# Landing semaphores for the expert rows loaded by the tail stage

A Trainium2 kernel in raw Bass, reviewed for correctness before it was run.

## The reference

~~~python
import jax, jax.numpy as jnp
from jax import lax
import numpy as np
D_MODEL = 2048
BATCH = 1
SEQ = 256
DEPTH = 1
DEC_BATCH = 8
DEC_SEQ = 1
PAST_LEN = 1024
PAGE_SIZE = 128
M_HEADS = 4
M_DK = 256
M_DV = 256
M_CHUNK = 64
A_HEADS = 16
A_KV_HEADS = 4
A_HEAD_DIM = 64
A_GROUP = A_HEADS // A_KV_HEADS
WINDOW = 128
A_BLOCK = WINDOW
M_QK_W = M_HEADS * M_DK
M_V_W = M_HEADS * M_DV
A_Q_W = A_HEADS * A_HEAD_DIM
A_KV_W = A_KV_HEADS * A_HEAD_DIM
SPLIT_SIZES = (M_QK_W, M_QK_W, M_V_W, M_V_W, M_HEADS, M_HEADS, A_Q_W, A_KV_W, A_KV_W)
IN_COLS = 2 * M_QK_W + 2 * M_V_W + 2 * M_HEADS + A_Q_W + 2 * A_KV_W
MIX_WIDTH = M_V_W + A_Q_W
N_GROUPS = 4
EXPERTS_PER_GROUP = 8
N_EXPERTS = N_GROUPS * EXPERTS_PER_GROUP
TOP_K = 2
D_EXPERT = 512
MOE_BLOCK = 128
PLE_DIM = 256
EPS = 1e-6
kernel_name = 'hymba_mlstm_swa_hmoe_step'
def rmsnorm(x, g):
    xf = x.astype(jnp.float32)
    r = lax.rsqrt(jnp.mean(xf * xf, axis=-1, keepdims=True) + EPS)
    return (xf * r).astype(x.dtype) * g
def split_in(z):
    offs = np.cumsum(np.array(SPLIT_SIZES))[:-1].tolist()
    return jnp.split(z, offs, axis=-1)
def mlstm_prepare(mq, mk, mv, mi, mf, b_i, b_f):
    B, T = mq.shape[:2]
    f32 = jnp.float32
    q = mq.reshape(B, T, M_HEADS, M_DK).transpose(0, 2, 1, 3).astype(f32)
    k = mk.reshape(B, T, M_HEADS, M_DK).transpose(0, 2, 1, 3).astype(f32) * (M_DK ** -0.5)
    v = mv.reshape(B, T, M_HEADS, M_DV).transpose(0, 2, 1, 3).astype(f32)
    i_pre = (mi.astype(f32) + b_i.astype(f32)).transpose(0, 2, 1)
    logf = jax.nn.log_sigmoid(mf.astype(f32) + b_f.astype(f32)).transpose(0, 2, 1)
    return q, k, v, i_pre, logf
def mlstm_chunk(carry, inp):
    c0, n0, m0 = carry
    q, k, v, i_pre, logf = inp
    L = q.shape[2]
    F = jnp.cumsum(logf, axis=-1)
    a = i_pre - F
    m_t = F + jnp.maximum(m0[..., None], lax.cummax(a, axis=2))
    dec0 = jnp.exp(F + m0[..., None] - m_t)
    causal = jnp.tril(jnp.ones((L, L), dtype=bool))
    log_d = (F - m_t)[..., :, None] + a[..., None, :]
    d = jnp.exp(jnp.where(causal, log_d, -jnp.inf))
    w = jnp.einsum('bhtk,bhsk->bhts', q, k) * d
    num = jnp.einsum('bhts,bhsv->bhtv', w, v) + dec0[..., None] * jnp.einsum('bhvk,bhtk->bhtv', c0, q)
    den = jnp.sum(w, axis=-1) + dec0 * jnp.einsum('bhk,bhtk->bht', n0, q)
    h = num / jnp.maximum(jnp.abs(den), jnp.exp(-m_t))[..., None]
    m_end = m_t[..., -1]
    w_end = jnp.exp(F[..., -1:] + a - m_end[..., None])
    dec_end = jnp.exp(F[..., -1] + m0 - m_end)
    c1 = dec_end[..., None, None] * c0 + jnp.einsum('bhs,bhsv,bhsk->bhvk', w_end, v, k)
    n1 = dec_end[..., None] * n0 + jnp.einsum('bhs,bhsk->bhk', w_end, k)
    return (c1, n1, m_end), h
def mlstm_prompt(q, k, v, i_pre, logf):
    B, H, T, _ = q.shape
    nc = T // M_CHUNK
    def to_chunks(a):
        a = a.reshape((B, H, nc, M_CHUNK) + a.shape[3:])
        return jnp.moveaxis(a, 2, 0)
    f32 = jnp.float32
    carry0 = (jnp.zeros((B, H, M_DV, M_DK), f32), jnp.zeros((B, H, M_DK), f32), jnp.zeros((B, H), f32))
    carry, h = lax.scan(mlstm_chunk, carry0, tuple(to_chunks(a) for a in (q, k, v, i_pre, logf)))
    h = jnp.moveaxis(h, 0, 2).reshape(B, H, T, M_DV)
    return h, carry
def mlstm_out(h, mo, g_mh):
    B, H, T, _ = h.shape
    h = h.transpose(0, 2, 1, 3)
    h = h * lax.rsqrt(jnp.mean(h * h, axis=-1, keepdims=True) + EPS)
    h = h.reshape(B, T, M_V_W).astype(mo.dtype) * g_mh
    return h * jax.nn.sigmoid(mo)
def sink_attention(q, k, v, allowed, sinks):
    s = jnp.einsum('...thgd,...khd->...hgtk', q, k).astype(jnp.float32) * (A_HEAD_DIM ** -0.5)
    s = jnp.where(allowed, s, -jnp.inf)
    sink = sinks.astype(jnp.float32).reshape(A_KV_HEADS, A_GROUP, 1, 1)
    mx = jnp.maximum(jnp.max(s, axis=-1, keepdims=True), sink)
    e = jnp.exp(s - mx)
    p = e / (jnp.sum(e, axis=-1, keepdims=True) + jnp.exp(sink - mx))
    return jnp.einsum('...hgtk,...khd->...thgd', p.astype(v.dtype), v)
def swa_prompt(aq, ak, av, sinks):
    B, T, _ = aq.shape
    nb = T // A_BLOCK
    q = aq.reshape(B, nb, A_BLOCK, A_KV_HEADS, A_GROUP, A_HEAD_DIM)
    k = ak.reshape(B, nb, A_BLOCK, A_KV_HEADS, A_HEAD_DIM)
    v = av.reshape(B, nb, A_BLOCK, A_KV_HEADS, A_HEAD_DIM)
    pad = jnp.zeros_like(k[:, :1])
    k2 = jnp.concatenate([jnp.concatenate([pad, k[:, :-1]], axis=1), k], axis=2)
    v2 = jnp.concatenate([jnp.concatenate([pad, v[:, :-1]], axis=1), v], axis=2)
    blk = jnp.arange(nb)[:, None] * A_BLOCK
    qpos = blk + jnp.arange(A_BLOCK)[None, :]
    kpos = blk - A_BLOCK + jnp.arange(2 * A_BLOCK)[None, :]
    diff = qpos[:, :, None] - kpos[:, None, :]
    allowed = (diff >= 0) & (diff < WINDOW) & (kpos[:, None, :] >= 0)
    o = sink_attention(q, k2, v2, allowed[None, :, None, None], sinks)
    kf = ak.reshape(B, T, A_KV_HEADS, A_HEAD_DIM)
    vf = av.reshape(B, T, A_KV_HEADS, A_HEAD_DIM)
    return o.reshape(B, T, A_Q_W), kf[:, -WINDOW:], vf[:, -WINDOW:]
def swa_sample(aq, ak, av, buf_k, buf_v, sinks):
    B, T, _ = aq.shape
    q = aq.reshape(B, T, A_KV_HEADS, A_GROUP, A_HEAD_DIM)
    k_all = jnp.concatenate([buf_k.astype(ak.dtype), ak.reshape(B, T, A_KV_HEADS, A_HEAD_DIM)], axis=1)
    v_all = jnp.concatenate([buf_v.astype(av.dtype), av.reshape(B, T, A_KV_HEADS, A_HEAD_DIM)], axis=1)
    qpos = WINDOW + jnp.arange(T)
    kpos = jnp.arange(WINDOW + T)
    diff = qpos[:, None] - kpos[None, :]
    allowed = (diff >= 0) & (diff < WINDOW)
    o = sink_attention(q, k_all, v_all, allowed, sinks)
    return o.reshape(B, T, A_Q_W), k_all[:, -WINDOW:], v_all[:, -WINDOW:]
def token_mix(x, g_mix, w_in, b_igate, b_fgate, g_mh, attn_sinks, w_out, state):
    h = rmsnorm(x, g_mix)
    mq, mk, mv, mo, mi, mf, aq, ak, av = split_in(h @ w_in)
    q, k, v, ip, lf = mlstm_prepare(mq, mk, mv, mi, mf, b_igate, b_fgate)
    if state is None:
        h_m, (c, n, m) = mlstm_prompt(q, k, v, ip, lf)
        o_a, kw, vw = swa_prompt(aq, ak, av, attn_sinks)
    else:
        c0, n0, m0, kb, vb = state
        f32 = jnp.float32
        (c, n, m), h_m = mlstm_chunk((c0.astype(f32), n0.astype(f32), m0.astype(f32)), (q, k, v, ip, lf))
        o_a, kw, vw = swa_sample(aq, ak, av, kb, vb, attn_sinks)
    o_m = mlstm_out(h_m, mo, g_mh)
    y = x + jnp.concatenate([o_m, o_a], axis=-1) @ w_out
    dt = x.dtype
    return y, (c.astype(dt), n.astype(dt), m.astype(dt), kw, vw)
def hier_moe(h, w_router_g, b_router_g, w_router_e, b_router_e, w_gate, w_up, w_down):
    B, T, D = h.shape
    hf = h.reshape(B * T, D)
    n_tok = B * T
    f32 = jnp.float32
    hr = hf.astype(f32)
    g_logits = hr @ w_router_g.astype(f32) + b_router_g.astype(f32)
    g_probs = jax.nn.softmax(g_logits, axis=-1)
    g_idx = jnp.argmax(g_logits, axis=-1)
    g_w = jnp.take_along_axis(g_probs, g_idx[:, None], axis=-1)
    e_logits = (hr @ w_router_e.astype(f32) + b_router_e.astype(f32)).reshape(n_tok, N_GROUPS, EXPERTS_PER_GROUP)
    e_logits = jnp.take_along_axis(e_logits, g_idx[:, None, None], axis=1)[:, 0]
    top_l, top_i = lax.top_k(e_logits, TOP_K)
    weights = g_w * jax.nn.softmax(top_l, axis=-1)
    expert = g_idx[:, None] * EXPERTS_PER_GROUP + top_i
    n_assign = n_tok * TOP_K
    e_flat = expert.reshape(n_assign)
    tok_flat = jnp.arange(n_assign) // TOP_K
    order = jnp.argsort(e_flat)
    e_sorted = e_flat[order]
    tok_sorted = tok_flat[order]
    w_sorted = weights.reshape(n_assign)[order]
    counts = jnp.bincount(e_flat, length=N_EXPERTS)
    padded = ((counts + MOE_BLOCK - 1) // MOE_BLOCK) * MOE_BLOCK
    pad_end = jnp.cumsum(padded)
    pad_start = pad_end - padded
    start = jnp.cumsum(counts) - counts
    dest = pad_start[e_sorted] + (jnp.arange(n_assign) - start[e_sorted])
    n_rows = (-(-n_assign // MOE_BLOCK) + N_EXPERTS) * MOE_BLOCK
    n_blocks = n_rows // MOE_BLOCK
    x_pad = jnp.zeros((n_rows, D), h.dtype).at[dest].set(hf[tok_sorted])
    block_expert = jnp.minimum(jnp.searchsorted(pad_end, jnp.arange(n_blocks) * MOE_BLOCK, side='right'), N_EXPERTS - 1)
    def expert_block(args):
        xb, e = args
        return (jax.nn.silu(xb @ w_gate[e]) * (xb @ w_up[e])) @ w_down[e]
    y_pad = lax.map(expert_block, (x_pad.reshape(n_blocks, MOE_BLOCK, D), block_expert)).reshape(n_rows, D)
    y = y_pad[dest] * w_sorted[:, None].astype(h.dtype)
    out = jax.ops.segment_sum(y, tok_sorted, num_segments=n_tok)
    return out.reshape(B, T, D)
def channel_mix(x, p_i, g_ffn, w_router_g, b_router_g, w_router_e, b_router_e, w_gate, w_up, w_down,
                g_ple, w_ple_gate, w_ple_proj):
    x = x + hier_moe(rmsnorm(x, g_ffn), w_router_g, b_router_g, w_router_e, b_router_e, w_gate, w_up, w_down)
    gate = jax.nn.sigmoid(rmsnorm(x, g_ple) @ w_ple_gate)
    return x + gate * (p_i.astype(x.dtype) @ w_ple_proj)
def setup_inputs(seed: int = 0) -> dict:
    key = jax.random.key(seed)
    ks = jax.random.split(key, 32)
    f32 = jnp.float32
    def nrm(k, shape, scale):
        return jax.random.normal(k, shape, f32) * scale
    D = D_MODEL
    return {
        'x_prompt': nrm(ks[0], (BATCH, SEQ, D), 1.0),
        'x_sample': nrm(ks[1], (DEC_BATCH, DEC_SEQ, D), 1.0),
        'p_prompt': nrm(ks[2], (DEPTH, BATCH, SEQ, PLE_DIM), 1.0),
        'p_sample': nrm(ks[3], (DEPTH, DEC_BATCH, DEC_SEQ, PLE_DIM), 1.0),
        'state_mlstm_C': nrm(ks[4], (DEPTH, DEC_BATCH, M_HEADS, M_DV, M_DK), 0.1),
        'state_mlstm_n': nrm(ks[5], (DEPTH, DEC_BATCH, M_HEADS, M_DK), 0.5),
        'state_mlstm_m': nrm(ks[6], (DEPTH, DEC_BATCH, M_HEADS), 1.0),
        'state_swa_k': nrm(ks[7], (DEPTH, DEC_BATCH, WINDOW, A_KV_HEADS, A_HEAD_DIM), 1.0),
        'state_swa_v': nrm(ks[8], (DEPTH, DEC_BATCH, WINDOW, A_KV_HEADS, A_HEAD_DIM), 1.0),
        'g_mix': 1.0 + nrm(ks[9], (DEPTH, D), 0.05),
        'w_in': nrm(ks[10], (DEPTH, D, IN_COLS), D ** -0.5),
        'b_igate': nrm(ks[11], (DEPTH, M_HEADS), 0.1),
        'b_fgate': 3.0 + 3.0 * jax.random.uniform(ks[12], (DEPTH, M_HEADS), f32),
        'g_mh': 1.0 + nrm(ks[13], (DEPTH, M_V_W), 0.05),
        'attn_sinks': nrm(ks[14], (DEPTH, A_HEADS), 0.5),
        'w_out': nrm(ks[15], (DEPTH, MIX_WIDTH, D), MIX_WIDTH ** -0.5),
        'g_ffn': 1.0 + nrm(ks[16], (DEPTH, D), 0.05),
        'w_router_g': nrm(ks[17], (DEPTH, D, N_GROUPS), D ** -0.5),
        'b_router_g': nrm(ks[18], (DEPTH, N_GROUPS), 0.01),
        'w_router_e': nrm(ks[19], (DEPTH, D, N_EXPERTS), D ** -0.5),
        'b_router_e': nrm(ks[20], (DEPTH, N_EXPERTS), 0.01),
        'w_gate': nrm(ks[21], (DEPTH, N_EXPERTS, D, D_EXPERT), D ** -0.5),
        'w_up': nrm(ks[22], (DEPTH, N_EXPERTS, D, D_EXPERT), D ** -0.5),
        'w_down': nrm(ks[23], (DEPTH, N_EXPERTS, D_EXPERT, D), D_EXPERT ** -0.5),
        'g_ple': 1.0 + nrm(ks[24], (DEPTH, D), 0.05),
        'w_ple_gate': nrm(ks[25], (DEPTH, D, D), D ** -0.5),
        'w_ple_proj': nrm(ks[26], (DEPTH, PLE_DIM, D), PLE_DIM ** -0.5),
        'g_final': 1.0 + nrm(ks[27], (D,), 0.05),
    }
def reference(x_prompt, x_sample, p_prompt, p_sample, state_mlstm_C, state_mlstm_n, state_mlstm_m,
              state_swa_k, state_swa_v, g_mix, w_in, b_igate, b_fgate, g_mh, attn_sinks, w_out, g_ffn,
              w_router_g, b_router_g, w_router_e, b_router_e, w_gate, w_up, w_down, g_ple, w_ple_gate,
              w_ple_proj, g_final):
    xp, xs = x_prompt, x_sample
    sp = [[], [], [], [], []]
    ss = [[], [], [], [], []]
    for l in range(DEPTH):
        mix_w = (g_mix[l], w_in[l], b_igate[l], b_fgate[l], g_mh[l], attn_sinks[l], w_out[l])
        ch_w = (g_ffn[l], w_router_g[l], b_router_g[l], w_router_e[l], b_router_e[l], w_gate[l], w_up[l],
                w_down[l], g_ple[l], w_ple_gate[l], w_ple_proj[l])
        xp, st_p = token_mix(xp, *mix_w, None)
        xp = channel_mix(xp, p_prompt[l], *ch_w)
        st_in = (state_mlstm_C[l], state_mlstm_n[l], state_mlstm_m[l], state_swa_k[l], state_swa_v[l])
        xs, st_s = token_mix(xs, *mix_w, st_in)
        xs = channel_mix(xs, p_sample[l], *ch_w)
        for j in range(5):
            sp[j].append(st_p[j])
            ss[j].append(st_s[j])
    y_prompt = rmsnorm(xp, g_final)
    y_sample = rmsnorm(xs, g_final)
    return (y_prompt, y_sample,
            jnp.stack(sp[0]), jnp.stack(sp[1]), jnp.stack(sp[2]), jnp.stack(sp[3]), jnp.stack(sp[4]),
            jnp.stack(ss[0]), jnp.stack(ss[1]), jnp.stack(ss[2]), jnp.stack(ss[3]), jnp.stack(ss[4]))
_drawn_inputs = setup_inputs
def setup_inputs(seed=0):
    import zlib
    import numpy as np
    out = dict(_drawn_inputs(seed))
    spreads = {}
    factors = {'attn_sinks': 4.213, 'b_router_g': 3.329, 'b_router_e': 3.255, 'g_ple': 6.6}
    for name, (base, spread) in spreads.items():
        noise = np.random.default_rng([zlib.crc32(name.encode()), seed]).standard_normal(out[name].shape)
        drawn = base * np.exp(spread * noise) if base else spread * noise
        out[name] = __import__('jax').numpy.asarray(drawn.astype(out[name].dtype))
    for name, factor in factors.items():
        out[name] = (out[name] * factor).astype(out[name].dtype)
    return out
~~~

## The kernel before

This version failed with a semaphore race:

~~~text
SemaphoreRace: DVE (I-5660) waits for semaphore $250 t_landed0 >= 16, which can be met by SP (I-4956) (incremented it to 16) and also by SP (I-4961) (incremented it to 64): on hardware the wait may pass after either.
~~~

Parts that the change does not touch are left out, as marked.

~~~python
from collections import namedtuple
from contextlib import ExitStack
import numpy as np
import concourse.bass as bass
from concourse import mybir
F32 = mybir.dt.float32
F32R = mybir.dt.float32r
I32 = mybir.dt.int32
ALU = mybir.AluOpType
ACT = mybir.ActivationFunctionType
AX = mybir.AxisListType.X
P = 128
D = 2048
KD = D // P
SEQ, NS = 256, 8
NT = SEQ + NS
TILES = ((0, P), (P, P), (SEQ, NS))
MH, DK = 4, 256
AH, KV, HD = 16, 4, 64
WIN = 128
NG, NE, EPG = 4, 32, 8
DE = 512
PLE = 256
EPS = 1e-6
A_GROUPS = 3
X_GROUPS = 6
O_GROUPS = 4
GW = 512
CK = 4
NCH = KD // CK
SLOTS = 32
PASSES = -(-NT // SLOTS)
RAW = 6
LEAD = 6
SPL = 3
EK = 8
EI = 2
ECH = 3 * EI
C_SLOTS = 3
NONE = 4096.0
BIG = 1.0e30
AQ0, AK0, AV0 = 0, 8, 10
MQ0, MK0, MV0, MO0 = 12, 20, 28, 36
NPT = 44
C_MQ, C_GATES, C_AQ = 0, 4096, 4104
GROUP_TILES = (AQ0, AQ0 + 4, AK0, MK0, MK0 + 4, MV0, MV0 + 4, MQ0, MQ0 + 4, MO0, MO0 + 4)
# ... lines 47 to 58 left out
class Core:
    def __init__(self, nc, ctx, groups):
        self.nc, self.ctx = nc, ctx
        self.ps = ctx.enter_context(nc.psum_tensor("ps", [P, 8, 512], F32))
# ... lines 63 to 80 left out
    def sem(self, name, ctx=None):
        return (ctx or self.ctx).enter_context(self.nc.semaphore(name))
    def sb(self, name, shape, dt=F32, ctx=None):
        return (ctx or self.ctx).enter_context(self.nc.sbuf_tensor(name, shape, dt))
def weight_group(w, col):
    return w.rearrange("(k p) c -> p k c", p=P)[:, :, col]
def load_chunk(core, sp, q):
    g, c, _ = core.chunks[q]
    G = core.groups[g]
# ... lines 90 to 95 left out
    k = G.k0 + c * CK
    src = weight_group(G.weights, slice(G.col, G.col + GW))[:, k:k + CK, :]
    sp.dma_start(core.raw[:, q % NCH, :].rearrange("p (k c) -> p k c", k=CK), src).then_inc(core.raw_landed[q % NCH], 16)
def wait_copied(core, engine, g, j):
# ... lines 100 to 102 left out
def project_chunk(core, pe, xT, q):
# ... lines 104 to 106 left out
    def tile(j, k):
        return nc.tensor.matmul(ps[:, j, 0:NT], core.raw[:, q % NCH, k * GW + j * P:k * GW + (j + 1) * P],
                                xT[:, core.groups[g].k0 + c * CK + k, :], start=(c == 0 and k == 0),
                                stop=(last and k == CK - 1))
# ... lines 111 to 268 left out
def mix_project(core, w, hT, pT, m, ctx):
    nc, ps = core.nc, core.ps
    S = lambda name, shape, dt=F32: core.sb(name, shape, dt, ctx)
# ... lines 272 to 287 left out
    with nc.Block() as block:
# ... lines 289 to 354 left out
        def _(dve):
            link = chain(dve, core.dve_chain)
            V = nc.vector
# ... lines 358 to 404 left out
def attention(core, w, out, hT, pT, mixT, ctx):
    nc, ps = core.nc, core.ps
    S = lambda name, shape, dt=F32: core.sb(name, shape, dt, ctx)
# ... lines 408 to 421 left out
    UNITS = 2 * KV
# ... lines 423 to 667 left out
def mlstm(core, w, out, hT, pT, mixT, m, ctx):
    nc, ps = core.nc, core.ps
    S = lambda name, shape, dt=F32: core.sb(name, shape, dt, ctx)
# ... lines 671 to 696 left out
    with nc.Block() as block:
# ... lines 698 to 937 left out
        def _(dve):
            link = chain(dve, core.dve_chain)
            V = nc.vector
# ... lines 941 to 1058 left out
            link(V.tensor_tensor(mixT[:, 0:8, SEQ:NT], num[:], pT[:, MO0:MO0 + 8, SEQ:NT], ALU.mult))
def out_project(core, w, part, mixT, oT):
    nc, ps = core.nc, core.ps
    first_group = A_GROUPS + X_GROUPS + 2 + O_GROUPS
    with nc.Block() as block:
# ... lines 1064 to 1076 left out
        def _(dve):
            for g in range(4):
# ... lines 1079 to 1082 left out
                for j in range(4):
                    bank_done(core, dve, first_group + g, j)
                    nc.vector.tensor_tensor(oT[:, 4 * g + j, :], ps[:, j, 0:NT], part[:, 4 * g + j, :], ALU.add
                                            ).then_inc(core.copied["V"], 1)
            add_turned(core, dve, 3)
    core.turned_banks += 12
def project_and_turn(core, pe, xT, oT, first_group, wait_ready):
# ... lines 1090 to 1100 left out
    for g in range(4):
        G = core.groups[first_group + g]
# ... lines 1103 to 1107 left out
def add_turned(core, dve, g):
    nc, ps = core.nc, core.ps
    for t, (_, rows) in enumerate(TILES):
        n = 3 * g + t
        dve.wait_ge(core.turned, core.turned_banks + n + 1)
        x = core.x_res[0:rows, t, g * GW:(g + 1) * GW]
        nc.vector.tensor_tensor(x, x, ps[0:rows, 4 + n % 4, :], ALU.add).then_inc(core.added, 1)
def expert_chunk(core, w, m, i, e, at):
# ... lines 1116 to 1118 left out
def ring_slot(core, at):
    half = ECH // 2
    part = core.raw[:, 2 * at:2 * at + 2, :] if at < half else core.more[:, 2 * (at - half):2 * (at - half) + 2, :]
    return part.rearrange("p a c -> p (a c)")
def router(core, w, xT, rt, ctx):
    nc, ps = core.nc, core.ps
    S = lambda name, shape, dt=F32: core.sb(name, shape, dt, ctx)
    NL = NG + NE
# ... lines 1127 to 1137 left out
    with nc.Block() as block:
# ... lines 1139 to 1196 left out
        def _(dve):
            link = chain(dve, core.dve_chain)
            V = nc.vector
# ... lines 1200 to 1240 left out
def experts(core, w, rt, rows, ydram, ctx):
    nc, ps = core.nc, core.ps
    S = lambda name, shape, dt=F32: core.sb(name, shape, dt, ctx)
    xe = S("xe", [P, GW])
    xT = S("xT_slots", [P, EK, EI * SLOTS])
    gu = S("gu", [P, 2, DE])
    sig, hid = S("sig", [P, 4, SLOTS]), S("hid", [P, 4, SLOTS])
    yq = S("yq", [P, GW])
    fold = S("fold", [P, SLOTS])
    spread = S("slot_spread", [SLOTS, P])
# ... lines 1251 to 1266 left out
    GATE, UP, XB, GB, YB = 0, 1, 2, 3, 4
# ... lines 1268 to 1302 left out
    with nc.Block() as block:
# ... lines 1304 to 1322 left out
        def _(act):
# ... lines 1324 to 1340 left out
            for n in range(12):
                g, t = divmod(n, 3)
                act.wait_ge(q["pp_ready"], n + 1)
                if t < 2:
                    dst, src = tail["pp"][:, t, g * GW:(g + 1) * GW], ps[:, 5 + t, :]
                else:
                    dst, src = tail["pps"][:, g * P:(g + 1) * P], ps[:, 7, 0:P]
# ... lines 1348 to 1351 left out
        def _(dve):
            V = nc.vector
# ... lines 1354 to 1387 left out
        def _(pe):
# ... lines 1389 to 1398 left out
            def project(m, i, n):
                pe.wait_ge(landed[m * EI + i], n * 16 + 16)
                for k in range(EK):
                    own = slice(k % 4 * SLOTS, (k % 4 + 1) * SLOTS)
                    last = nc.tensor.matmul(ps[own, (GATE, UP)[m], :], xT[:, k, i * SLOTS:(i + 1) * SLOTS],
                                            chunk(m * EI + i)[:, k * GW:(k + 1) * GW], start=(i == 0 and k < 4),
                                            stop=(i == EI - 1 and k >= 4))
                last.then_inc(q["chunk_used"], 1)
            def folded(m, n):
                pe.wait_ge(q["gu_copied"], 2 * n + (m + 1))
                for j in range(4):
                    last = nc.tensor.matmul(ps[:, GB, (m * 4 + j) * SLOTS:(m * 4 + j + 1) * SLOTS],
                                            gu[:, m, :].rearrange("p (i r k) -> p i k r", i=EI, k=2)[:, j // 2, j % 2], fold[:], start=True, stop=True)
                last.then_inc(q[("gate_folded", "up_folded")[m]], 1)
            def down(n):
                pe.wait_ge(q["h_ready"], n + 1)
                for i in range(EI):
                    pe.wait_ge(landed[2 * EI + i], n * 16 + 16)
                    for k in range(2):
                        for a in range(4):
                            last = nc.tensor.matmul(ps[a * SLOTS:(a + 1) * SLOTS, YB, :], hid[:, 2 * i + k, :],
                                                    chunk(2 * EI + i)[:, k * D + a * GW:k * D + (a + 1) * GW],
                                                    start=(i + k == 0), stop=(i + k == EI))
                    last.then_inc(q["chunk_used"], 1)
            def body(p):
                for t in range(3):
                    pe.wait_ge(q["hot_ready"], p * 3 + (t + 1))
                    for e in range(NE):
                        last = nc.tensor.matmul(ps[0:SLOTS, GB, 2 * e:2 * e + 2], hot[:, e, :], rt["ids"][:, t, e, :],
                                                start=(t == 0 and e == 0), stop=(t == 2), skip_group_check=True)
                    last.then_inc(q["hot_used"], 1)
                pe.wait_ge(q["dispatch_step"], p * 3 + 3)
                nc.tensor.matmul(ps[:, YB, 0:2 * NE], spread[:], tabs[:].rearrange("p e i -> p (e i)"), start=True, stop=True
                                 ).then_inc(q["spread_done"], 1)
                x_turn(p * (NE + 1))
                with pe.Fori(0, NE) as e:
                    n = p * NE + e
                    pe.wait_ge(q["x_copied"], p * (NE + 1) + e + 1)
                    project(0, 0, n)
                    project(0, 1, n)
                    project(1, 0, n)
                    folded(0, n)
                    project(1, 1, n)
                    folded(1, n)
                    down(n)
                    x_turn(p * (NE + 1) + e + 1)
            passes(pe, body)
            for g in range(4):
                for t in range(3):
                    n = 3 * g + t
                    if n >= 3:
                        pe.wait_ge(q["pp_copied"], n - 2)
                    for k in range(2):
                        if t < 2:
                            last = nc.tensor.matmul(ps[:, 5 + t, :], core.pinT[:, k, t * P:(t + 1) * P],
                                                    core.wp[:, k, g * GW:(g + 1) * GW], start=(k == 0), stop=(k == 1))
                            continue
                        for a in range(4):
                            c = g * GW + a * P
                            last = nc.tensor.matmul(ps[a * SLOTS:(a + 1) * SLOTS, 7, 0:P], core.pinT[:, k, SEQ:],
                                                    core.wp[:, k, c:c + P], start=(k == 0), stop=(k == 1))
                    last.then_inc(q["pp_ready"], 1)
            pe.wait_ge(q["pp_copied"], 10)
            nc.tensor.matmul(ps[:, 5, 0:2], spread[:], rt["wt"][0:SLOTS, :, 2], start=True, stop=True
                             ).then_inc(q["pp_ready"], 1)
        @block.gpsimd
        def _(pool):
            def wait(sem, value):
                pool.wait_ge(sem, value)
                pool.sem_inc(q["pool_tick"], 1)
            def gather(column, ix):
                wait(q["x_turned"], ix + 1)
                nc.gpsimd.tensor_copy(gi[:], gat[:, column]).then_inc(q["gather_idx"], 1)
                wait(q["gather_idx"], ix + 1)
                pool.indirect_dma_start(out=xe[:], out_offset=None, in_=rows4,
                                        in_offset=bass.IndirectOffsetOnAxis(ap=gi[:, 0:1], axis=0),
                                        bounds_check=4 * NT - 1, oob_is_err=False).then_inc(q["gathered"], 16)
            def scatter(column, iy):
                nc.gpsimd.tensor_copy(si[:], sca[:, column]).then_inc(q["scatter_idx"], 1)
                wait(q["scatter_idx"], iy + 1)
                wait(q["y_copied"], iy + 1)
                pool.indirect_dma_start(out=y4, out_offset=bass.IndirectOffsetOnAxis(ap=si[:, 0:1], axis=0),
                                        in_=yq[:], in_offset=None,
                                        bounds_check=8 * NT - 1, oob_is_err=False).then_inc(q["y_stored"], 16)
            def body(p):
                wait(q["wide_ready"], p * 3 + 3)
                gather(slice(0, 1), p * (NE + 1))
                with pool.Fori(0, NE) as e:
                    n = p * NE + e
                    gather(bass.ds(e + 1, 1), p * (NE + 1) + e + 1)
                    wait(q["y_stored"], n * 16)
                    scatter(bass.ds(e, 1), n)
                wait(q["y_stored"], p * (16 * NE) + 16 * NE)
                pool.sem_inc(q["pass_done"], 1)
            passes(pool, body)
def tail_stage(core, w, rt, ydram, out_p, out_s, ctx):
    nc, ps = core.nc, core.ps
    S = lambda name, shape, dt=F32: core.sb(name, shape, dt, ctx)
    tail = core.tail
    xs, yb, ybs, wts, pp, pps = (tail[n] for n in ("xs", "yb", "ybs", "wts", "pp", "pps"))
    gain_row = S("gain_final", [P, D])
    xT = S("gate_xT", [P, KD, SEQ])
    xsT = S("gate_xsT", [P, KD, SLOTS])
    gate = S("gate", [P, 3, GW])
    junk = S("gate_junk", [P, GW])
    gain_s = S("gain_s", [P, GW])
    ss, roots = S("gate_ss", [P, 3, 4]), S("gate_roots", [P, 3])
    fs, froots = S("final_ss", [P, 3, 4]), S("final_roots", [P, 3])
    y = [yb[:, t, 0, :] for t in range(2)]
    ys = ybs[:, 0, :]
    names = ("t_landed0 t_landed1 t_landed_s t_gain x_added xT_turned xT_copied xsT_copied t_squared t_total t_mean "
             "t_root t_ready w_used gate_done gate_ready x_updated y_weighted y_scaled t_stored").split()
    q = {n: core.sem(n) for n in names}
    landed_before = 16 * (len(core.chunks) // NCH)
    y2 = ydram.rearrange("(t i) d -> t (i d)", i=2)
    T0, SMP, T1 = 0, 1, 2
    early = [(T0, 0), (T0, 1), (T0, 2), (T0, 3), (SMP, 0), (T1, 0), (T1, 1), (T1, 2), (T1, 3)]
    tile = {T0: 0, T1: 1}
    def added(kind, part):
        return early.index((kind, part)) + 1
    with nc.Block() as block:
        @block.gpsimd
        def _(pool):
            link = chain(pool, core.pool_chain)
            link(nc.gpsimd.memset(ss[:], 0.0))
            link(nc.gpsimd.memset(fs[:], 0.0))
            link(nc.gpsimd.memset(gain_s[:], 0.0))
            pool.sem_inc(q["t_gain"], 1)
        @block.sync
        def _(sp):
            def rows(t, part):
                src = y2[t * P:(t + 1) * P, :].rearrange("t (i d) -> t i d", i=2)[:, :, part * GW:(part + 1) * GW]
                sp.dma_start(yb[:, t, :, part * GW:(part + 1) * GW], src).then_inc(q[f"t_landed{t}"], 16)
            def weights(g, c):
                if g and c < NCH - 1:
                    sp.wait_ge(q["w_used"], (g - 1) * (NCH - 1) + c + 1)
                elif g:
                    sp.wait_ge(q["gate_done"], 3 * g)
                src = weight_group(w["w_ple_gate"][0], slice(g * GW, (g + 1) * GW))[:, c * CK:(c + 1) * CK, :]
                sp.dma_start(core.raw[:, c, :].rearrange("p (k c) -> p k c", k=CK), src).then_inc(core.raw_landed[c], 16)
            rows(0, 0)
            weights(0, 0)
            rows(0, 1)
            rows(0, 2)
            weights(0, 1)
            rows(0, 3)
            for a in range(4):
                for i in range(2):
                    src = y2[SEQ:NT, i * D:(i + 1) * D].rearrange("s (g a c) -> s a g c", g=4, a=4)[:, a]
                    sp.dma_start(ybs[a * SLOTS:a * SLOTS + NS, i, :].rearrange("s (g c) -> s g c", g=4), src
                                 ).then_inc(q["t_landed_s"], 16)
            weights(0, 2)
            rows(1, 0)
            rows(1, 1)
            weights(0, 3)
            rows(1, 2)
            rows(1, 3)
            sp.wait_ge(q["t_gain"], 1)
            gain = w["g_final"].rearrange("(o d) -> o d", o=1)
            sp.dma_start(gain_row[:], gain.to_broadcast([P, D])).then_inc(q["t_gain"], 16)
            for a in range(4):
                src = gain.rearrange("o (g a c) -> o a g c", g=4, a=4)[:, a].to_broadcast([NS, 4, P])
                sp.dma_start(gain_s[a * SLOTS:a * SLOTS + NS, :].rearrange("s (g c) -> s g c", g=4), src).then_inc(q["t_gain"], 16)
            for g in range(1, 4):
                for c in range(NCH):
                    weights(g, c)
            sp.wait_ge(q["y_scaled"], 2)
            for i in range(2):
                sp.dma_start(out_p[0, 0:P, i * (D // 2):(i + 1) * (D // 2)], y[0][:, i * (D // 2):(i + 1) * (D // 2)]
                             ).then_inc(q["t_stored"], 16)
            sp.wait_ge(q["y_scaled"], 3)
            for a in range(4):
                dst = out_s.rearrange("b s (g a c) -> (b s) a g c", g=4, a=4)[:, a]
                sp.dma_start(dst, ys[a * SLOTS:a * SLOTS + NS, :].rearrange("s (g c) -> s g c", g=4)).then_inc(q["t_stored"], 16)
            sp.wait_ge(q["y_scaled"], 5)
            for i in range(2):
                sp.dma_start(out_p[0, P:SEQ, i * (D // 2):(i + 1) * (D // 2)], y[1][:, i * (D // 2):(i + 1) * (D // 2)]
                             ).then_inc(q["t_stored"], 16)
            sp.wait_ge(q["t_stored"], 8 * 16)
        @block.tensor
        def _(pe):
            def turn(m):
                kind, part = early[m]
                pe.wait_ge(q["x_added"], m + 1)
                if m == 6:
                    pe.wait_ge(q["xsT_copied"], 1)
                elif m >= 2:
                    pe.wait_ge(q["xT_copied"], m - 1 - (m > 6))
                for k in range(4):
                    src = xs[:, k * P:(k + 1) * P] if kind == SMP else core.x_res[:, tile[kind], (part * 4 + k) * P:(part * 4 + k + 1) * P]
                    last = nc.tensor.transpose(ps[:, 6 + m % 2, k * P:(k + 1) * P], src, core.ident[:])
                last.then_inc(q["xT_turned"], 1)
            def prompt(t, g, c):
                n = 3 * g + 2 * t
                if c == 0 and g >= 2:
                    pe.wait_ge(q["gate_ready"], n - 5)
                pe.wait_ge(core.raw_landed[c], landed_before + 16 * (g + 1))
                if g == 0:
                    pe.wait_ge(q["xT_copied"], 4 * t + c + 1)
                for k in range(CK):
                    last = nc.tensor.matmul(ps[:, 2 * t + g % 2, :], xT[:, c * CK + k, t * P:(t + 1) * P],
                                            core.raw[:, c, k * GW:(k + 1) * GW], start=(c == 0 and k == 0),
                                            stop=(c == NCH - 1 and k == CK - 1))
                if t == 1 and c < NCH - 1:
                    last.then_inc(q["w_used"], 1)
                if c == NCH - 1:
                    last.then_inc(q["gate_done"], 1)
            def sample(g):
                if g == 0:
                    pe.wait_ge(q["xsT_copied"], 1)
                if g == 1:
                    pe.wait_ge(q["t_mean"], 2)
                if g >= 2:
                    pe.wait_ge(q["gate_ready"], 3 * g - 4)
                for k in range(KD):
                    for a in range(4):
                        last = nc.tensor.matmul(ps[a * SLOTS:(a + 1) * SLOTS, 4 + g % 2, 0:P], xsT[:, k, :],
                                                core.raw[:, k // CK, k % CK * GW + a * P:k % CK * GW + (a + 1) * P],
                                                start=(k == 0), stop=(k == KD - 1))
                last.then_inc(q["gate_done"], 1)
            def total(source, count, bank):
                pe.wait_ge(q["t_squared"], count)
                nc.tensor.matmul(ps[:, bank, 0:1], tail["same"][:], source, start=True, stop=True
                                 ).then_inc(q["t_total"], 1)
            turn(0)
            turn(1)
            prompt(0, 0, 0)
            turn(2)
            prompt(0, 0, 1)
            turn(3)
            prompt(0, 0, 2)
            turn(4)
            prompt(0, 0, 3)
            turn(5)
            sample(0)
            total(ss[:, SMP, 0:1], 5, 5)
            turn(6)
            prompt(1, 0, 0)
            turn(7)
            prompt(1, 0, 1)
            turn(8)
            prompt(1, 0, 2)
            prompt(1, 0, 3)
            for g in range(1, 4):
                for c in range(NCH):
                    prompt(0, g, c)
                sample(g)
                for c in range(NCH):
                    if g == 3 and c == 2:
                        pe.wait_ge(q["gate_ready"], 8)
                        total(fs[:, SMP, 0:1], len(early) + 8, 4)
                    prompt(1, g, c)
        @block.scalar
        def _(act):
            def take(m):
                kind, part = early[m]
                act.wait_ge(q["xT_turned"], m + 1)
                t = tile[kind]
                for k in range(4):
                    kk = 4 * part + k
                    ins = nc.scalar.activation(xT[:, kk, t * P:(t + 1) * P], ps[:, 6 + m % 2, k * P:(k + 1) * P], ACT.Copy,
                                               scale=core.gcols[:, 40 + kk:41 + kk])
                ins.then_inc(q["xT_copied"], 1)
            def square(m):
                kind, part = early[m]
                src = xs if kind == SMP else core.x_res[:, tile[kind], part * GW:(part + 1) * GW]
                if m:
                    act.wait_ge(q["t_squared"], m)
                else:
                    act.wait_ge(q["t_gain"], 1)
                act.wait_ge(q["x_added"], m + 1)
                nc.scalar.activation(junk[:], src, ACT.Square, accum_out=ss[:, kind, part:part + 1]).then_inc(q["t_squared"], 1)
            def root(dst, n):
                act.wait_ge(q["t_mean"], n)
                nc.scalar.activation(dst, dst, ACT.Sqrt).then_inc(q["t_root"], 1)
            for m, (kind, part) in enumerate(early):
                if kind != SMP:
                    take(m)
                square(m)
                if kind == SMP:
                    root(roots[:, T0:T0 + 1], 1)
            root(roots[:, SMP:SMP + 1], 2)
            root(roots[:, T1:T1 + 1], 3)
            squares = len(early)
            order = [(g, kind) for g in range(4) for kind in (T0, SMP, T1)]
            for n, (g, kind) in enumerate(order):
                act.wait_ge(q["gate_done"], n + 1)
                if n < 3:
                    act.wait_ge(q["t_ready"], n + 1)
                if n >= 3:
                    act.wait_ge(q["x_updated"], n - 2)
                if kind == SMP:
                    src, dst = ps[:, 4 + g % 2, 0:P], gate[:, kind, 0:P]
                else:
                    src, dst = ps[:, 2 * tile[kind] + g % 2, :], gate[:, kind, :]
                nc.scalar.activation(dst, src, ACT.Sigmoid, scale=roots[:, kind:kind + 1]).then_inc(q["gate_ready"], 1)
                if kind != SMP or g == 3:
                    act.wait_ge(q["x_updated"], n + 1)
                    act.wait_ge(q["t_squared"], squares)
                    src = xs if kind == SMP else core.x_res[:, tile[kind], g * GW:(g + 1) * GW]
                    one = fs[:, SMP, 0:1] if kind == SMP else fs[:, kind, g:g + 1]
                    nc.scalar.activation(junk[:], src, ACT.Square, accum_out=one).then_inc(q["t_squared"], 1)
                    squares += 1
                if g == 3:
                    root(froots[:, kind:kind + 1], 4 + (T0, SMP, T1).index(kind))
                    if kind != SMP:
                        act.wait_ge(q["t_ready"], 4 + (T0, SMP, T1).index(kind))
                        half = y[tile[kind]][:, 0:D // 2]
                        nc.scalar.activation(half, half, ACT.Copy, scale=froots[:, kind:kind + 1]).then_inc(q["y_scaled"], 1)
        @block.vector
        def _(dve):
            link = chain(dve, core.dve_chain)
            V = nc.vector
            def add(m):
                kind, part = early[m]
                if kind == SMP:
                    dve.wait_ge(q["t_landed_s"], 128)
                    x, rows, weights = xs, ybs, [wts[:, i:i + 1] for i in range(2)]
                else:
                    t = tile[kind]
                    dve.wait_ge(q[f"t_landed{t}"], 16 * (part + 1))
                    own = slice(part * GW, (part + 1) * GW)
                    x, rows, weights = core.x_res[:, t, own], yb[:, t, :, own], [rt["wt"][:, i, t:t + 1] for i in range(2)]
                link(V.scalar_tensor_tensor(x, rows[:, 0], weights[0], x, ALU.mult, ALU.add))
                V.scalar_tensor_tensor(x, rows[:, 1], weights[1], x, ALU.mult, ALU.add).then_inc(q["x_added"], 1)
            def inverse_root(src, dst, n):
                link(src)
                V.tensor_scalar(dst, dst, 1.0 / D, EPS, ALU.mult, ALU.add).then_inc(q["t_mean"], 1)
                dve.wait_ge(q["t_root"], n)
                V.reciprocal(dst, dst).then_inc(q["t_ready"], 1)
            for m in range(5):
                add(m)
            dve.wait_ge(q["xT_turned"], 5)
            bank = ps[:, 6, :].rearrange("p (k s) -> p k s", s=SLOTS)
            V.tensor_tensor(xsT[:], bank, core.gcols[:, 40:56].rearrange("p (k o) -> p k o", o=1).to_broadcast([P, KD, SLOTS]),
                            ALU.mult).then_inc(q["xsT_copied"], 1)
            dve.wait_ge(q["t_squared"], 4)
            inverse_root(V.tensor_reduce(roots[:, T0:T0 + 1], ss[:, T0, :], AX, ALU.add), roots[:, T0:T0 + 1], 1)
            for m in range(5, 9):
                add(m)
            dve.wait_ge(q["t_total"], 1)
            inverse_root(V.tensor_copy(roots[:, SMP:SMP + 1], ps[:, 5, 0:1]), roots[:, SMP:SMP + 1], 2)
            dve.wait_ge(q["t_squared"], len(early))
            inverse_root(V.tensor_reduce(roots[:, T1:T1 + 1], ss[:, T1, :], AX, ALU.add), roots[:, T1:T1 + 1], 3)
            order = [(g, kind) for g in range(4) for kind in (T0, SMP, T1)]
            for n, (g, kind) in enumerate(order):
                dve.wait_ge(q["gate_ready"], n + 1)
                if kind == SMP:
                    own = slice(g * P, (g + 1) * P)
                    o, p, x, gain, dst = gate[:, kind, 0:P], pps[:, own], xs[:, own], gain_s[:, own], ys[:, own]
                else:
                    t, own = tile[kind], slice(g * GW, (g + 1) * GW)
                    o, p, x, gain, dst = gate[:, kind, :], pp[:, t, own], core.x_res[:, t, own], gain_row[:, own], y[t][:, own]
                link(V.tensor_tensor(o, o, p, ALU.mult))
                V.tensor_tensor(x, x, o, ALU.add).then_inc(q["x_updated"], 1)
                dve.wait_ge(q["x_updated"], n + 1)
                if n == 0:
                    dve.wait_ge(q["t_gain"], 81)
                V.tensor_tensor(dst, x, gain, ALU.mult).then_inc(q["y_weighted"], 1)
                if g < 3:
                    continue
                one = froots[:, kind:kind + 1]
                i = (T0, SMP, T1).index(kind)
                if kind == SMP:
                    dve.wait_ge(q["t_total"], 2)
                    inverse_root(V.tensor_copy(one, ps[:, 4, 0:1]), one, 4 + i)
                else:
                    dve.wait_ge(q["t_squared"], len(early) + (7 if kind == T0 else 9))
                    inverse_root(V.tensor_reduce(one, fs[:, kind, :], AX, ALU.add), one, 4 + i)
                dve.wait_ge(q["t_ready"], 4 + i)
                dve.wait_ge(q["y_weighted"], n + 1)
                scaled = ys if kind == SMP else y[tile[kind]][:, D // 2:D]
                V.tensor_scalar(scaled, scaled, one, None, ALU.mult).then_inc(q["y_scaled"], 1)
def projection_groups(w):
    def groups(weights, cols, k0, k1, banks):
        return [Group(weights, c, k0, k1, banks) for c in cols]
    wi, wo = w["w_in"][0], w["w_out"][0]
    four = [g * GW for g in range(O_GROUPS)]
    tiles = [(t - MQ0) * P + C_MQ for t in GROUP_TILES[A_GROUPS:]]
    return (groups(wi, [C_AQ + g * GW for g in range(A_GROUPS)], 0, KD, "AAVV")
            + groups(wi, tiles[:X_GROUPS], 0, KD, "AAVV") + groups(wi, tiles[X_GROUPS:], 0, KD, "AAAA")
            + groups(wo, four, KD // 2, KD, "AAAA") + groups(wo, four, 0, KD // 2, "VVVV"))
def build(nc, w, out):
    with ExitStack() as ctx:
        core = Core(nc, ctx, projection_groups(w))
        core.raw = core.sb("raw", [P, RAW, 2048])
        core.x_res = core.sb("x_res", [P, 3, D])
        core.gain_row = core.sb("gain_row", [P, D])
        core.x_landed = core.sem("x_landed")
        core.gates_landed = core.sem("gates_landed")
        core.gain_landed = core.sem("gain_landed")
        core.gcols_turned = core.sem("gcols_turned")
        core.state_landed = [core.sem(f"state_landed{i}") for i in range(C_SLOTS)]
        rows = nc.dram_tensor("ffn_rows", (NT, D), F32, kind="Internal").ap()
        ydram = nc.dram_tensor("expert_rows", (2 * NT, D), F32, kind="Internal").ap()
        core.amax_rows = nc.dram_tensor("amax_rows", (MH, SEQ), F32, kind="Internal").ap()
        core.kq_rows = nc.dram_tensor("kq_rows", (NS, 2 * MH * DK), F32, kind="Internal").ap()
        core.ident, core.ones = core.sb("ident", [P, P]), core.sb("ones", [P, P])
        core.upper, core.gcols = core.sb("upper", [P, P]), core.sb("gcols", [P, 56])
        core.eps, core.grows = core.sb("eps", [P, 1]), core.sb("grows", [56, P])
        with ExitStack() as mix:
            S = lambda name, shape: core.sb(name, shape, F32, mix)
            hT, mixT, pT = S("hT", [P, KD, NT]), S("mixT", [P, KD, NT]), S("pT", [P, NPT, NT])
            m = {"cols": S("cols", [P, 3, 2, MH]), "col": S("col", [P, 6, 8]), "sg": S("sg", [NS, 10, MH]),
                 "tab": S("tab", [P, 3, NS, MH]), "mend": S("mend", [MH, 2]), "cst": core.x_res,
                 "et": core.gain_row[:, 0:MH * 384].rearrange("p (h c) -> p h c", h=MH)}
            with ExitStack() as s:
                core.wg8 = core.sb("wg8", [P, KD, 32 + MH], F32, s)
                constants(core, w)
                with ExitStack() as s2:
                    xn = core.sb("xn", [P, 3, D], F32, s2)
                    norm_stage(core, xn, hT, s2, gain_cols=core.gcols[:, 0:16])
                mix_project(core, w, hT, pT, m, s)
            with ExitStack() as s:
                attention(core, w, out, hT, pT, mixT, s)
            with ExitStack() as s:
                mlstm(core, w, out, hT, pT, mixT, m, s)
            with ExitStack() as s:
                oT = core.sb("oT", [P, KD, NT], F32, s)
                out_project(core, w, hT, mixT, oT)
        core.expert_landed = [core.sem(f"expert_landed{i}") for i in range(ECH)]
        rt = {"slot": core.sb("slot", [P, SLOTS], F32), "ids": core.sb("ids", [P, 3, NE, 2], F32),
              "level": core.sb("level", [P, PASSES], F32), "wt": core.sb("wt_tok", [P, 2, 3], F32),
              "rank": core.sb("rank", [P, 3, NE], F32), "need": core.sb("need", [P, PASSES], F32)}
        core.pin, core.wp = core.sb("pin", [P, 3, PLE]), core.sb("wp", [P, 2, D])
        core.pinT = core.sb("pinT", [P, 2, SEQ + SLOTS])
        core.ple_loaded = core.sem("ple_inputs_loaded")
        core.more = core.sb("more", [P, RAW, 2048])
        core.tail = {"xs": core.gain_row[:, 0:GW], "ybs": core.gain_row[:, GW:3 * GW].rearrange("p (i c) -> p i c", i=2),
                     "pps": core.gain_row[:, 3 * GW:4 * GW], "pp": core.more[:, 0:2, :],
                     "yb": core.more[:, 2:6, :].rearrange("p (t i) d -> p t i d", i=2),
                     "wts": core.sb("wts", [P, 2]), "same": core.sb("same", [P, P]), "xs_landed": core.sem("xs_landed")}
        with ExitStack() as s:
# ... lines 1832 to 1839 left out
_INS = ("x_prompt x_sample p_prompt p_sample state_mlstm_C state_mlstm_n state_mlstm_m state_swa_k state_swa_v "
        "g_mix w_in b_igate b_fgate g_mh attn_sinks w_out g_ffn w_router_g b_router_g w_router_e b_router_e "
        "w_gate w_up w_down g_ple w_ple_gate w_ple_proj g_final").split()
_STATE = {"C": (MH, DK, DK), "n": (MH, DK), "m": (MH,), "k": (WIN, KV, HD), "v": (WIN, KV, HD)}
_OUTS = {"y_prompt": (1, SEQ, D), "y_sample": (NS, 1, D),
         **{f"prompt_{n}": (1, 1, *s) for n, s in _STATE.items()},
         **{f"sample_{n}": (1, NS, *s) for n, s in _STATE.items()}}
def kernel(**inputs):
# ... lines 1848 to 1851 left out
    for name in _INS:
        a = np.ascontiguousarray(inputs[name])
        arrays[f"in_{name}"] = a
        w[name] = nc.dram_tensor(f"in_{name}", a.shape, mybir.dt.from_np(a.dtype), kind="ExternalInput").ap()
    for name, shape in _OUTS.items():
        out[name] = nc.dram_tensor(f"out_{name}", shape, F32, kind="ExternalOutput").ap()
# ... lines 1858 to 1861 left out
~~~

## The change

The tail stage brings the two expert rows of each prompt token back from DRAM in four column parts per token tile, so that the residual add, the transposes and the gate projection can begin on the first part while the rest is still arriving. Each of the eight prompt loads now signals a landing semaphore of its own, named by tile and part. The vector engine waits for 16 on the semaphore of exactly the part it is about to add.

~~~diff
--- before.py
+++ after.py
@@ -1505,9 +1505,9 @@
     ss, roots = S("gate_ss", [P, 3, 4]), S("gate_roots", [P, 3])
     fs, froots = S("final_ss", [P, 3, 4]), S("final_roots", [P, 3])
     y = [yb[:, t, 0, :] for t in range(2)]
     ys = ybs[:, 0, :]
-    names = ("t_landed0 t_landed1 t_landed_s t_gain x_added xT_turned xT_copied xsT_copied t_squared t_total t_mean "
+    names = ("t_landed00 t_landed01 t_landed02 t_landed03 t_landed10 t_landed11 t_landed12 t_landed13 t_landed_s t_gain x_added xT_turned xT_copied xsT_copied t_squared t_total t_mean "
              "t_root t_ready w_used gate_done gate_ready x_updated y_weighted y_scaled t_stored").split()
     q = {n: core.sem(n) for n in names}
     landed_before = 16 * (len(core.chunks) // NCH)
     y2 = ydram.rearrange("(t i) d -> t (i d)", i=2)
@@ -1527,9 +1527,9 @@
         @block.sync
         def _(sp):
             def rows(t, part):
                 src = y2[t * P:(t + 1) * P, :].rearrange("t (i d) -> t i d", i=2)[:, :, part * GW:(part + 1) * GW]
-                sp.dma_start(yb[:, t, :, part * GW:(part + 1) * GW], src).then_inc(q[f"t_landed{t}"], 16)
+                sp.dma_start(yb[:, t, :, part * GW:(part + 1) * GW], src).then_inc(q[f"t_landed{t}{part}"], 16)
             def weights(g, c):
                 if g and c < NCH - 1:
                     sp.wait_ge(q["w_used"], (g - 1) * (NCH - 1) + c + 1)
                 elif g:
@@ -1715,9 +1715,9 @@
                     dve.wait_ge(q["t_landed_s"], 128)
                     x, rows, weights = xs, ybs, [wts[:, i:i + 1] for i in range(2)]
                 else:
                     t = tile[kind]
-                    dve.wait_ge(q[f"t_landed{t}"], 16 * (part + 1))
+                    dve.wait_ge(q[f"t_landed{t}{part}"], 16)
                     own = slice(part * GW, (part + 1) * GW)
                     x, rows, weights = core.x_res[:, t, own], yb[:, t, :, own], [rt["wt"][:, i, t:t + 1] for i in range(2)]
                 link(V.scalar_tensor_tensor(x, rows[:, 0], weights[0], x, ALU.mult, ALU.add))
                 V.scalar_tensor_tensor(x, rows[:, 1], weights[1], x, ALU.mult, ALU.add).then_inc(q["x_added"], 1)
~~~

## The check

The check is the build for the chip, then a run in the instruction-level simulator with its race detector on. The run must end, and the outputs must be finite and agree with the reference within bounds. The ways it can end:

A. it passes
B. a data race: two accesses to the same memory (SBUF, PSUM or DRAM) that nothing orders, a PSUM bank conflict among them
C. a semaphore race: a wait that different increments can meet, or an increment or clear that is not ordered with a wait and can change what the wait sees
D. deadlock or hang: instructions wait on each other for ever, whether the build finds the cycle, the simulator stops, or the run times out
E. NaN or inf turns up in an output or on the way
F. wrong values: finite, but they differ from the reference by more than the check allows
G. a read of memory that was never written or still holds another tile's data, or an access out of bounds
H. the build refuses the kernel: no space, an operand or instruction that the hardware rules do not allow, or a check of the builder such as low-precision accumulation
I. the chip stops the program with an error

## The review, before the run

**The changed waits.** Before, four loads in flight shared `t_landed0`, so `>= 16` could be met by any of them. The Trainium skill's page "DMA: Bandwidth & Descriptors" asks for one semaphore per in-flight slot.
- `rows(t, part)` now increments `q[f"t_landed{t}{part}"]` once by 16. `add(m)` waits for 16 on the same name, with `t = tile[kind]` in {0, 1} and `part` 0 to 3.
- All eight names are in the list, and no use of the old names is visible.
- The awaited load covers both `i` planes of `own`, which is all that `add` reads.

**Other DMA semaphores in the stage.**
- `t_landed_s`: 4×2 loads, wait 128, the full total.
- `t_gain`: one Pool increment plus 5×16 gives 81. The loads start only after `sp.wait_ge(q["t_gain"], 1)`, so ACT's `>= 1` can only mean the memsets.
- `t_stored`: 2+4+2 stores, wait 128.
- `raw_landed[c]`: 60 earlier chunks over 4 give 15 each. Reloads wait on `w_used` or `gate_done`, which follow PE's wait on the previous load. One load per semaphore is in flight.

**`y_scaled`, the least trusted place.** ACT and DVE both increment it, and SP waits for 2, 3 and 5.
- For 2, DVE's sample increment must not stand in for ACT's T0 half. That DVE step needs `gate_ready` 11, which ACT issues after its T0 half in program order.
- For 3, ACT's T1 half needs `t_ready` 6, which DVE raises after the sample scaling.
- Both arguments rest on in-order completion within one engine. They hold on that basis.

**PSUM banks.**
- Prompt uses bank `2*t + g%2`. Reuse waits `gate_ready >= n-5`, which is the reader two groups back.
- Sample uses banks 4 and 5 and waits `3*g-4`. `sample(1)` waits `t_mean` 2, after DVE has copied the total from bank 5.
- The final total in bank 4 waits `gate_ready` 8, the g=2 sample reader.
- `turn` uses banks 6 and 7. m=6 waits `xsT_copied`; m=5, 7 and 8 wait for 4, 5 and 6 copies. These match the takes, since the sample turn is not counted.

**Counts.** `t_squared` is 9 after the early parts, then 16, 17 and 18 for T0, sample and T1 at g=3. These match `+7`, `+8` and `+9`. `gate_done` follows T0, sample, T1 on PE, the order ACT expects.

**Deadlock.**
- ACT's first `root` needs DVE past `xT_turned` 5. That needs only three copies and five adds.
- The sample root at the end runs ACT square, PE total, DVE mean, ACT root, with no back edge.
- SP waits on nothing before the early loads.

**Buffer reuse.** `y[t]` overlays the `i=0` plane of `yb`. DVE writes it after the add that read it was linked. `gate[:, kind]` is rewritten only after `x_updated >= n-2`. `x_res` is updated after `gate_ready`, which follows the turns and the early squares.

**Uninitialised reads.** `ss`, `fs` and `gain_s` are memset before use. Rows 8 to 31 of each sample block in `xs` and `ybs` must be finite, because the `same` matmul would spread a NaN. Their setup is in code not shown. The wait on `xs_landed` is also not shown and must sit in an earlier stage.

**Build.** Only the semaphore count changes: 6 more, held to the end. The old first name was $250 out of 256, and 20 names were allocated from there. Ids must therefore be reused from freed scopes, and the remaining margin is not visible. SBUF and instructions are unchanged.

**Numerics.** No arithmetic changes. The earlier failure came at DVE's first wait in the tail, so the rest of that stage may not have been exercised. The trace above found no fault in it.

Chances: A 0.72, B 0.05, C 0.08, D 0.03, E 0.01, F 0.04, G 0.02, H 0.04, I 0.01.

Forecast: A

## The result

The version passed the check.

## Why

**The changed waits.** The earlier try decides this part. It failed on `semaphore $250 t_landed0 >= 16`, which I-4956 (to 16) and I-4961 (to 64) could both meet.

In code order, SP issues `rows(0, 0)`, `weights(0, 0)`, `rows(0, 1)`, `rows(0, 2)`, `weights(0, 1)`, `rows(0, 3)`. With `g` equal to 0, no wait stands between these six loads. If they are numbered in sequence, I-4956 is the first and I-4961 the sixth. Four row loads could therefore be in flight on one semaphore, and a threshold of 16 could not say which part had landed. The Trainium skill's page "DMA: Bandwidth & Descriptors" says why: each load's 16 increments come from engines that finish independently.

Now `.then_inc(q[f"t_landed{t}{part}"], 16)` runs once per name, and `dve.wait_ge(q[f"t_landed{t}{part}"], 16)` asks for all of that load's count. The load fills `yb[:, t, :, own]`, both planes that `add` reads. That and the semaphore list are the only differences between the two versions.

Two slips nearby, both not run:
- New names with the old threshold `16 * (part + 1)` would hang DVE at part 1, which waits for 32 where only 16 ever arrive.
- Indexing by `kind` instead of `tile[kind]` would look up `t_landed20` for T1, a name that does not exist.

**Semaphores that are still shared.** `t_landed_s` takes eight loads, and its one wait is for 128, the whole sum, so no subset can meet it. `t_gain` takes 1 from Pool and 80 from five loads. SP issues those loads only after `sp.wait_ge(q["t_gain"], 1)`, so ACT's wait for 1 can only be met by Pool, and DVE waits for the full 81. A wait that some but not all of several loads in flight could meet would repeat the earlier failure.

**`y_scaled`.** ACT and DVE both raise it, and SP waits for 2, 3 and 5. Its value 2 must mean both halves of T0.
- DVE's sample increment needs `gate_ready` 11, which ACT raises after its own T0 half.
- ACT's T1 half needs `t_ready` 6, which DVE raises after scaling the sample.

Moving ACT's half-scaling behind the whole gate loop would let the sample increment stand in for it (not run).

**Weight slots.** The 60 earlier chunks give `landed_before` = 240. Each reload waits on `w_used` or `gate_done`, raised by PE after it used the previous contents, so one load per `raw_landed[c]` is in flight.

**PSUM banks.** Prompt banks wait `gate_ready` at `n - 5`: 1 and 3 for g=2, the readers of g=0. The last total in bank 4 waits for 8, the reader of sample group 2.

**What stays open.** The code that fills rows 8 to 31 of each sample block, the body of `chain` and the wait on `xs_landed` are left out. The pass says they serve, not how. The build accepted 26 tail semaphores where there had been 20, but how many ids remain free is not shown.

## On a chip

Nothing shown ran on a chip. By the Trainium skill's page "DMA: Bandwidth & Descriptors", the 16 engines of a load finish independently and only the full count of 16 means that the data has landed; the code now waits for that count on each of the eight prompt loads, so another landing order should not matter here. The numerical margin on the chip, for instance of the `Sqrt` and `Sigmoid` activations, is not settled by anything shown.

## The review in hindsight

The forecast was right. The deciding step was to match each increment with its wait by name and count ("increments `q[f"t_landed{t}{part}"]` once by 16") and then to put the same question to every other DMA semaphore of the stage. That second step mattered, because the earlier failure named DVE's first wait in the tail and so gave little evidence about what follows.

Three places rest on less than the wording suggests.
- "ACT's `>= 1` can only mean the memsets" rules out the loads. It does not say why `pool.sem_inc(q["t_gain"], 1)`, which is not attached to a memset, comes after the memsets have finished. That depends on `link`, whose body is left out. Its use in `inverse_root`, where the next instruction reads the linked result, suggests that it waits for completion.
- "That needs only three copies and five adds" omits the weight loads. PE reaches `turn(4)` only after `prompt(0, 0, 2)`, which waits on `raw_landed[2]`. SP issues that load without a wait, so the conclusion stands.
- "Ids must therefore be reused from freed scopes" is one reading of `$250`. A numbering that does not run upward would also fit, and the pass does not choose between them.

## What to carry to other kernels

When several DMA loads are in flight at once with no wait between them, give each its own semaphore, or let a wait for any of them be for the sum of them all. While they overlap, a rising threshold on a shared semaphore does not say which load has landed. When splitting a semaphore, change the threshold together with the name, check that increment and wait form the name from the same indices, and count the added semaphores against the 256 on the core, of which some are reserved. After fixing the first reported race, trace the rest of the stage as well, since the failed run may have stopped before reaching it.
